# Give the Vector engine's last add its own semaphore, `s_end`, and wait on it before the section's semaphore clear

A Trainium2 kernel in Tile, reviewed for correctness before it was run.

## The reference

~~~python
import numpy as np
def setup_inputs():
    batch, seq, d_model, r = 16, 512, 768, 16
    return {
        "x": np.random.randn(batch, seq, d_model).astype(np.float32),
        "A": np.random.randn(d_model, r).astype(np.float32) * 0.1,
        "B": np.random.randn(r, d_model).astype(np.float32) * 0.1,
        "scale": 0.5,
    }
def reference(x: np.ndarray, A: np.ndarray, B: np.ndarray, scale: float) -> np.ndarray:
    lora = np.matmul(np.matmul(x, A), B)
    return (x + scale * lora).astype(np.float32)
import numpy as _np_drawn
_drawn = setup_inputs
def setup_inputs():
    _np_drawn.random.seed(5108608)
    return _drawn()
~~~

## The kernel before

This version failed with a semaphore race:

~~~text
SemaphoreRace: DVE (I-287) increments semaphore 131:s_sum from 4 to 5 and is not ordered after SP (I-85)'s wait for it >= 4, which can be met by Pool (I-143) (incremented it to 4) and also by this update: on hardware the wait may pass after either.
~~~

~~~python
from contextlib import ExitStack
import concourse.bass as bass
import concourse.tile as tile
from concourse import bass_utils, mybir
from concourse.bass import ds, ts
from concourse._compat import with_exitstack
MM_DT = mybir.dt.float16
PARTS = [8, 8, 16, 16, 16]
GROUP = 8
SUB = 4
APART = 4
SETS, SET = 3, 4
@with_exitstack
def tile_lora_fused_kernel(
    ctx: ExitStack,
    tc: tile.TileContext,
    x: bass.AP,
    A: bass.AP,
    B: bass.AP,
    scale: bass.AP,
    out: bass.AP,
):
    nc = tc.nc
    fp32 = mybir.dt.float32
    P = 128
    Q = 32
    NQ = P // Q
    x2 = x.flatten_outer_dims()
    out2 = out.flatten_outer_dims()
    T, D = x2.shape
    R = A.shape[1]
    NC = D // 64
    NG = sum(PARTS) // GROUP
    PAIRS = GROUP // 2
    assert sum(PARTS) * P == T and NG * GROUP == sum(PARTS)
    sc = float(scale)
    def sb(name, shape, dtype):
        return nc.alloc_sbuf_tensor(name, shape, dtype).ap()
    def ps(name, shape):
        return nc.alloc_psum_tensor(name, shape, fp32).ap()
    ROOM = sum(PARTS[:-1])
    x_all = sb("x_sb", [P, ROOM, D], fp32)
    a_rows = sb("a_rows", [P, 64 * R], fp32)
    a_t = sb("a_t", [P, 2, R, Q], fp32)
    w_one = sb("w_one", [Q, NC, 2, R], MM_DT)
    b_rows = sb("b_rows", [P, D], fp32)
    b_half = sb("b_half", [P, D], MM_DT)
    pick = sb("pick", [P, NQ, Q], MM_DT)
    w_bd = sb("w_bd", [P, NC, 2, P], MM_DT)
    b_mm = sb("b_mm", [P, D], MM_DT)
    xn = sb("xn", [P, GROUP, D], MM_DT)
    xt = sb("xt", [P, GROUP, D], MM_DT)
    y_bd = sb("y_bd", [P, GROUP, P], MM_DT)
    moved = sb("moved", [P, 2, 2, D], fp32)
    lora = [ps(f"lora_ps{i}", [P, 2, D]) for i in range(2)]
    y_ps = ps("ps_yt", [P, GROUP, Q])
    sems = []
    def sem(name):
        sems.append(nc.alloc_semaphore(name))
        return sems[-1]
    parts = []
    where = []
    tok = 0
    for i, S in enumerate(PARTS):
        parts.append(tok)
        where += [(i, s) for s in range(S)]
        tok += S * P
    def memory(t2, i, s, n):
        S = PARTS[i]
        return t2[ds(parts[i], S * P), :].rearrange("(p s) d -> p s d", s=S)[:, ds(s, n), :]
    def held(i, s, n):
        return tiles(where.index((i, s)), n)
    def tiles(t, n):
        return x_all[:, ds(t % ROOM, n), :]
    LOADS = [
        (0, 0, 2), (0, 2, 6), (1, 0, 8), (2, 0, 8), (2, 8, 8), (3, 0, 16), (4, 0, 8), (4, 8, 8)
    ]
    s_load = [sem(f"s_load{k}") for k in range(len(LOADS))]
    def load_of(t):
        i, s = where[t]
        return next(k for k, ld in enumerate(LOADS) if ld[0] == i and ld[1] <= s < ld[1] + ld[2])
    assert SETS * SET == NC
    s_a, s_b = sem("s_a"), sem("s_b")
    s_ready, s_brows, s_pick = sem("s_ready"), sem("s_brows"), sem("s_pick")
    s_w, s_bh, s_bp, s_bm = sem("s_w"), sem("s_bh"), sem("s_bp"), sem("s_bm")
    s_first, s_narrow, s_turned, s_taken = sem("s_first"), sem("s_narrow"), sem("s_turned"), sem("s_taken")
    s_y, s_spread, s_lora = sem("s_y"), sem("s_spread"), sem("s_lora")
    s_free = [sem(f"s_free{p}") for p in range(PAIRS)]
    s_out0, s_out1, s_raise = sem("s_out0"), sem("s_out1"), sem("s_raise")
    s_sum, s_out = tc.alloc_semaphore("s_sum"), tc.alloc_semaphore("s_out")
    MMS = 2 * NC
    STORES = [(0, 0, 8), (1, 0, 8), (2, 0, 16), (3, 0, 16), (4, 0, 16)]
    STORED = [where.index((i, s + n - 1)) // GROUP for i, s, n in STORES]
    section = ExitStack()
    section.enter_context(tc.tile_critical(sync_engine=mybir.EngineType.Pool, no_gpsimd_drain=True))
    def on_sync(e):
        def load(k):
            ld = LOADS[k]
            e.dma_start(out=held(*ld), in_=memory(x2, *ld)).then_inc(s_load[k], 16)
        def summed(k):
            e.wait_ge(s_sum, k + 1)
        def store(k, done):
            st = STORES[k]
            e.dma_start(out=memory(out2, *st), in_=held(*st)).then_inc(done, 16)
        load(0)
        load(1)
        e.wait_ge(s_ready, 1)
        blocks = A.rearrange("(c e) r -> c (e r)", e=64)
        for c in range(SETS):
            e.dma_start(
                out=a_rows[c : SET * SET : SET, :], in_=blocks[ds(c * SET, SET), :]
            ).then_inc(s_a, 16)
        e.wait_ge(s_brows, 1)
        e.dma_start(out=b_rows[0 : R * APART : APART, :], in_=B).then_inc(s_b, 16)
        for k in range(2, len(LOADS) - 2):
            load(k)
        for p in range(2, PAIRS):
            e.sem_inc(s_free[p], 1)
        summed(0)
        summed(1)
        e.wait_ge(s_lora, 2 * PAIRS + 2)
        store(0, s_out0)
        store(1, s_out1)
        e.wait_ge(s_out0, 16)
        load(len(LOADS) - 2)
        e.wait_ge(s_out1, 16)
        load(len(LOADS) - 1)
        for k in range(2, len(STORES) - 1):
            summed(k)
            e.wait_ge(s_raise, STORED[k] + 2)
            if k == 2:
                e.wait_ge(s_narrow, 3 * 6)
            store(k, s_out)
    here = set()
    def narrowed(e, copy, g, first, n=SUB):
        t = g * GROUP + first
        for k in dict.fromkeys(load_of(t + k) for k in range(n)):
            if (e, k) not in here:
                here.add((e, k))
                e.wait_ge(s_load[k], 16)
        if g:
            e.wait_ge(s_taken, g)
        ins = copy(out=xn[:, ds(first, n), :], in_=tiles(t, n))
        ins.then_inc(s_narrow if g else s_first if first else s_a, 1)
    LAST = PAIRS - 1
    def added(e, g):
        xs = tiles(g * GROUP + 2 * LAST, 2)
        e.wait_ge(s_lora, (g + 1) * PAIRS + 2)
        ins = e.tensor_tensor(out=xs, in0=xs, in1=moved[:, g % 2], op=mybir.AluOpType.add)
        if g in STORED:
            ins.then_inc(s_sum, 1)
    def on_gpsimd(e):
        e.memset(a_rows[0:Q], 0.0).then_inc(s_ready, 1)
        e.memset(b_rows, 0.0).then_inc(s_brows, 1)
        e.memset(pick, 0.0).then_inc(s_pick, 1)
        e.memset(w_bd.rearrange("p c k m -> p (c k m)").bitcast(fp32), 0.0)
        e.memset(y_bd.rearrange("p s m -> p (s m)").bitcast(fp32), 0.0).then_inc(s_ready, 1)
        e.wait_ge(s_pick, 1)
        e.affine_select(
            out=pick, in_=pick, compare_op=mybir.AluOpType.not_equal, fill=1.0, base=0,
            pattern=[[0, NQ], [-APART, Q]], channel_multiplier=1,
        ).then_inc(s_pick, 1)
        narrowed(e, e.tensor_copy, 0, 0, SUB // 2)
        e.wait_ge(s_pick, 2)
        e.wait_ge(s_b, 16)
        e.tensor_copy(out=b_half, in_=b_rows).then_inc(s_bh, 1)
        e.wait_ge(s_ready, 3)
        e.tensor_copy(
            out=w_one.rearrange("i (c e) k r -> i c e (k r)", c=SETS),
            in_=a_t[0:Q].rearrange("i k r (e c) -> i c e (k r)", c=SET)[:, 0:SETS, 0:SET, :],
        ).then_inc(s_w, 1)
        e.wait_ge(s_w, 1)
        for b in range(NQ):
            e.tensor_copy(
                out=w_bd[ds(b * Q, Q), :, :, ds(b * Q, R)], in_=w_one
            ).then_inc(s_w, 1)
            e.wait_ge(s_w, b + 2)
        for g in range(1, NG):
            narrowed(e, e.tensor_copy, g, SUB)
            if g > 1:
                added(e, g - 2)
        added(e, NG - 2)
    def on_scalar(e):
        narrowed(e, e.copy, 0, SUB // 2, SUB // 2)
        narrowed(e, e.copy, 0, SUB)
        e.wait_ge(s_bp, 1)
        e.copy(out=b_mm, in_=lora[0][:, 0, :]).then_inc(s_bm, 1)
        for g in range(NG):
            if g + 1 < NG:
                narrowed(e, e.copy, g + 1, 0)
            if g:
                e.wait_ge(s_lora, g * PAIRS)
            else:
                e.wait_ge(s_y, 1)
            for b in range(NQ):
                q = ds(b * Q, Q)
                last = e.mul(out=y_bd[q, :, q], in_=y_ps[q, :, :], mul=sc)
                if b == 0 and g + 1 < NG:
                    last.then_inc(s_narrow, 1)
            last.then_inc(s_spread, 1)
            if g:
                e.copy(out=moved[:, (g - 1) % 2], in_=lora[LAST % 2]).then_inc(s_free[LAST], 1)
    def on_vector(e):
        e.wait_ge(s_a, SETS * 16 + 1)
        e.transpose(
            out=a_t[0:Q].rearrange("i k r c -> i (k r) c"),
            in_=a_rows[0:Q].rearrange("c (i k r) -> c (k r) i", k=2, r=R),
        ).then_inc(s_ready, 1)
        def turned(first, n):
            ts = [v[:, ds(first, n), :].bitcast(fp32) for v in (xt, xn)]
            return e.transpose(out=ts[0], in_=ts[1])
        def summed(g, p):
            xs = tiles(g * GROUP + 2 * p, 2)
            e.wait_ge(s_lora, g * PAIRS + p + 1)
            ins = e.tensor_tensor(out=xs, in0=xs, in1=lora[p % 2], op=mybir.AluOpType.add)
            if p == LAST:
                ins.then_inc(s_sum, 1)
            elif g + 1 < NG or p + 2 < PAIRS:
                ins.then_inc(s_free[p], 1)
        for h in range(2):
            e.wait_ge(s_first, h + 1)
            ins = turned(h * SUB, SUB)
        ins.then_inc(s_turned, 1)
        for g in range(NG):
            if g + 1 < NG:
                e.wait_ge(s_narrow, 3 * (g + 1))
                turned(0, GROUP).then_inc(s_turned, 1)
            for p in range(PAIRS if g + 1 == NG else LAST):
                summed(g, p)
    def on_tensor(e):
        xv = xt.rearrange("p s (c j k) -> p s c j k", c=NC, k=2)
        def projected(first, last):
            for m in range(first, last):
                c, k = divmod(m, 2)
                mm = e.matmul(
                    y_ps, w_bd[:, c, k, :], xv[:, :, c, :, k],
                    start=(m == 0), stop=(m == MMS - 1),
                )
                if m == 0:
                    mm.then_inc(s_turned, -1)
                if m == 1:
                    mm.then_inc(s_taken, 1)
                if m == MMS - 1:
                    mm.then_inc(s_y, 1)
        def raised(p):
            if p == 0:
                e.wait_ge(s_spread, 1)
            free = s_free[(p + 2) % PAIRS]
            e.wait_ge(free, 1)
            t = lora[p % 2]
            mms = []
            for k in range(2):
                for n0, w in ((0, 512), (512, 256)) if k == 0 else ((0, 256), (256, 512)):
                    mms.append(e.matmul(
                        t[:, k, ds(n0, w)], y_bd[:, 2 * p + k, :], b_mm[:, ds(n0, w)],
                        start=True, stop=True,
                    ))
            if p == 0:
                mms[0].then_inc(s_raise, 1)
                mms[2].then_inc(s_spread, -1)
            mms[1].then_inc(free, -1)
            mms[-1].then_inc(s_lora, 1)
        e.wait_ge(s_pick, 2)
        e.wait_ge(s_bh, 1)
        for n0, w in ((0, 512), (512, 256)):
            last = e.matmul(
                lora[0][:, 0, ds(n0, w)], pick.rearrange("p b r -> p (b r)"),
                b_half[:, ds(n0, w)], start=True, stop=True,
            )
        last.then_inc(s_bp, 1)
        e.wait_ge(s_w, 1 + NQ)
        e.wait_ge(s_turned, 1)
        projected(0, MMS)
        e.wait_ge(s_bm, 1)
        with e.Fori(0, NG - 1):
            raised(0)
            raised(1)
            e.wait_ge(s_turned, 1)
            projected(0, MMS)
            raised(2)
            raised(3)
        for p in range(PAIRS):
            raised(p)
    on_sync(nc.sync)
    on_gpsimd(nc.gpsimd)
    on_scalar(nc.scalar)
    on_vector(nc.vector)
    on_tensor(nc.tensor)
    nums = [s.num for s in sems]
    assert nums == list(range(nums[0], nums[0] + len(nums)))
    nc.gpsimd.wait_ge(s_sum, len(STORED))
    nc.gpsimd.sem_clear(range(nums[0], nums[-1] + 1))
    section.close()
    with tc.tile_critical(sync_engine=mybir.EngineType.PE, no_gpsimd_drain=True) as so_far:
        nc.tensor.wait_ge(s_out, (len(STORES) - 3) * 16)
    last = nc.sync.dma_start(out=memory(out2, *STORES[-1]), in_=held(*STORES[-1]))
    tc.add_manual_dep(
        last.ins, so_far.name,
        mybir.DependencyInfo(mybir.DependencyClass.NoSync, mybir.DependencyReason.SCHED_ONLY),
    )
_INS = ['x', 'A', 'B', 'scale']
_OUTS = [((16, 512, 768), 'float32')]
_NUMBERS = {'scale': 0.5}
def kernel(**inputs):
    import numpy as _np
    import concourse.bacc as _bacc
    import concourse.tile as _tile
    from concourse import mybir as _mybir
    from concourse.bass_utils import run_bass_kernel_spmd as _run
    nc = _bacc.Bacc("TRN2", target_bir_lowering=False, num_devices=1)
    arrays, args = {}, []
    for name in _INS:
        if name in _NUMBERS:
            args.append(_NUMBERS[name])
            continue
        a = _np.ascontiguousarray(inputs[name])
        if a.dtype.kind in "iu":
            a = a.astype(_np.int64)
        arrays[f"in_{name}_dram"] = a
        args.append(nc.dram_tensor(f"in_{name}_dram", a.shape, _mybir.dt.from_np(a.dtype), kind="ExternalInput").ap())
    for i, (shape, dtype) in enumerate(_OUTS):
        dt = _mybir.dt.from_np(_np.dtype(dtype))
        args.append(nc.dram_tensor(f"out_{i}_dram", shape, dt, kind="ExternalOutput").ap())
    with _tile.TileContext(nc) as tc:
        tile_lora_fused_kernel(tc, *args)
    r = _run(nc, [arrays], core_ids=[0])
    got = tuple(r.results[0][f"out_{i}_dram"] for i in range(len(_OUTS)))
    return got[0]
~~~

## The change

The kernel computes `x + scale * (x @ A) @ B` over 64 token tiles in eight groups, with hand-placed semaphores inside one critical section. After the change `s_sum` counts only the GpSimd adds that release stores 0 to 3. The Vector engine's final add signals a new semaphore, `s_end`. GpSimd now waits for `s_sum` at 4 and `s_end` at 1 before it clears the section's semaphores and lets the last store go.

~~~diff
--- before.py
+++ after.py
@@ -86,8 +86,9 @@
     s_first, s_narrow, s_turned, s_taken = sem("s_first"), sem("s_narrow"), sem("s_turned"), sem("s_taken")
     s_y, s_spread, s_lora = sem("s_y"), sem("s_spread"), sem("s_lora")
     s_free = [sem(f"s_free{p}") for p in range(PAIRS)]
     s_out0, s_out1, s_raise = sem("s_out0"), sem("s_out1"), sem("s_raise")
+    s_end = sem("s_end")
     s_sum, s_out = tc.alloc_semaphore("s_sum"), tc.alloc_semaphore("s_out")
     MMS = 2 * NC
     STORES = [(0, 0, 8), (1, 0, 8), (2, 0, 16), (3, 0, 16), (4, 0, 16)]
     STORED = [where.index((i, s + n - 1)) // GROUP for i, s, n in STORES]
@@ -213,9 +214,9 @@
             xs = tiles(g * GROUP + 2 * p, 2)
             e.wait_ge(s_lora, g * PAIRS + p + 1)
             ins = e.tensor_tensor(out=xs, in0=xs, in1=lora[p % 2], op=mybir.AluOpType.add)
             if p == LAST:
-                ins.then_inc(s_sum, 1)
+                ins.then_inc(s_end, 1)
             elif g + 1 < NG or p + 2 < PAIRS:
                 ins.then_inc(s_free[p], 1)
         for h in range(2):
             e.wait_ge(s_first, h + 1)
@@ -287,9 +288,10 @@
     on_vector(nc.vector)
     on_tensor(nc.tensor)
     nums = [s.num for s in sems]
     assert nums == list(range(nums[0], nums[0] + len(nums)))
-    nc.gpsimd.wait_ge(s_sum, len(STORED))
+    nc.gpsimd.wait_ge(s_sum, len(STORED) - 1)
+    nc.gpsimd.wait_ge(s_end, 1)
     nc.gpsimd.sem_clear(range(nums[0], nums[-1] + 1))
     section.close()
     with tc.tile_critical(sync_engine=mybir.EngineType.PE, no_gpsimd_drain=True) as so_far:
         nc.tensor.wait_ge(s_out, (len(STORES) - 3) * 16)
~~~

## The check

The check is the build for the chip, then a run in the instruction-level simulator with its race detector on. The run must end, and the outputs must be finite and agree with the reference within bounds. The ways it can end:

A. it passes
B. a data race: two accesses to the same memory (SBUF, PSUM or DRAM) that nothing orders
C. a semaphore race: a wait that different increments can meet, or an increment or clear that is not ordered with a wait and can change what the wait sees
D. deadlock or hang: instructions wait on each other for ever, whether the build finds the cycle, the simulator stops, or the run times out
E. NaN or inf turns up in an output or on the way
F. wrong values: finite, but they differ from the reference by more than the check allows
G. a read of memory that was never written or still holds another tile's data, or an access out of bounds
H. the build refuses the kernel: no space, an operand or instruction that the hardware rules do not allow, or a check of the builder such as low-precision accumulation
I. the chip stops the program with an error

## The review, before the run

**`s_sum`, the reported fault.** `STORED` is [0, 1, 3, 5, 7]. `added(e, g)` runs for g = 0..6, so `if g in STORED` fires at 0, 1, 3 and 5: four increments, all from GpSimd in program order. SP waits for 1, 2, 3, 4 through `summed(k)`, and GpSimd waits for `len(STORED) - 1` = 4. With one incrementing engine, no foreign increment can meet a wait. The reported race is closed.

**`s_end`.** In `summed(g, p)`, p reaches `LAST` only when `g + 1 == NG`, so there is one increment and one wait of 1. It comes from `sem("s_end")`, before the two `tc.alloc_semaphore` calls, so `nums` stays contiguous. The semaphore count is modest (`s_sum` was number 131).

**What the clear must follow.** `sem_clear(range(nums[0], nums[-1] + 1))` zeroes everything made by `sem()`, so every wait on those semaphores must be ordered before it. Engine by engine:
- PE: its last matmul raises `s_lora` to 32. DVE's last add waits for 7*4+3+1 = 32, and `s_end` follows. Ordered.
- ACT: its last work gives `s_spread` and `s_free[3]`, which PE takes in the final `raised(0)` and `raised(1)`. Ordered.
- DVE: `s_end` is on its last instruction. Ordered.
- SP up to `load(len(LOADS) - 1)`: the waits on `s_lora`, `s_out0` and `s_out1` precede load 7. Its `s_load` is consumed before group 7. Ordered.
- SP after that load: `summed(2)`, `e.wait_ge(s_raise, STORED[k] + 2)` for 5, `e.wait_ge(s_narrow, 3 * 6)`, store 2, `summed(3)`, then `s_raise` for 7, store 3. From here SP signals only `s_out`, which is waited on by PE in the second critical section, after the clear.

No path leads from SP's waits on `s_raise` >= 5, `s_narrow` >= 18 and `s_raise` >= 7 to GpSimd's clear. Both semaphores come from `sem()` and lie inside the cleared range. `s_sum` and `s_out` are kept outside it, which is what a late SP wait requires; `s_raise` and `s_narrow` did not get that treatment.

In simulated time SP almost surely passes first. `s_sum` reaches 4 only after `added(5)` saw `s_lora` >= 26, when `s_raise` is already 7. The clear comes later, after `added(6)` and `s_end`. That is timing and not order: a late SP would find 0 and wait for ever. The earlier report came at DVE's last increment, just before the clear, so it could have hidden this one. **These waits against the clear deserve the least trust.**

**Other increments against waits.** `s_narrow` gets three per group, two from ACT and one from GpSimd. The next group's increments sit behind `s_taken`, hence behind DVE's wait. Increments 19 to 21 are not ordered after SP's wait for 18, but they are ordered after the 18th, so passing late is harmless. `s_raise` and `s_lora` have PE as sole incrementer. The `s_free` take-and-return counts balance: in group 7 only pairs 0 and 1 return a token, and `raised(2)` and `raised(3)` take them.

**Data.** Store k needs DVE's three pairs and GpSimd's one. `added(g)` waits for `s_lora` at (g+1)*4+2, which implies DVE finished pair 2 of group g through `s_free[2]`. Tiles 48 to 63 reuse slots 0 to 15 only after `s_out0` and `s_out1`.

A smaller doubt is `added(6)`. It carries no increment and `no_gpsimd_drain=True` removes the drain. The last store therefore relies on GpSimd's section-end signal covering that add. This comes after the clear.

**Numerics and build.** Shapes, PSUM use, fp16 operands and arithmetic are unchanged. No deadlock appears, since both new wait values are reached.

Chances: A 0.26, B 0.06, C 0.59, D 0.03, E 0.01, F 0.02, G 0.01, H 0.01, I 0.01.

Forecast: C.

## The result

The version failed with a semaphore race.

~~~text
SemaphoreRace: Pool (I-395) clears semaphore 118:s_narrow from 21 to 0 and is not ordered after SP (I-83)'s wait for it >= 18, which this update can make false again: on hardware the wait may pass before that, after it, or never.
~~~

## The repair

A later version passed the same check. Against the failing version:

~~~diff
--- before.py
+++ after.py
@@ -132,6 +132,7 @@
             if k == 2:
                 e.wait_ge(s_narrow, 3 * 6)
             store(k, s_out)
+        e.sem_inc(s_end, 1)
     here = set()
     def narrowed(e, copy, g, first, n=SUB):
         t = g * GROUP + first
@@ -148,7 +149,7 @@
         xs = tiles(g * GROUP + 2 * LAST, 2)
         e.wait_ge(s_lora, (g + 1) * PAIRS + 2)
         ins = e.tensor_tensor(out=xs, in0=xs, in1=moved[:, g % 2], op=mybir.AluOpType.add)
-        if g in STORED:
+        if g in STORED or g + 2 == NG:
             ins.then_inc(s_sum, 1)
     def on_gpsimd(e):
         e.memset(a_rows[0:Q], 0.0).then_inc(s_ready, 1)
@@ -289,8 +290,8 @@
     on_tensor(nc.tensor)
     nums = [s.num for s in sems]
     assert nums == list(range(nums[0], nums[0] + len(nums)))
-    nc.gpsimd.wait_ge(s_sum, len(STORED) - 1)
-    nc.gpsimd.wait_ge(s_end, 1)
+    nc.gpsimd.wait_ge(s_sum, len(STORED))
+    nc.gpsimd.wait_ge(s_end, 2)
     nc.gpsimd.sem_clear(range(nums[0], nums[-1] + 1))
     section.close()
     with tc.tile_critical(sync_engine=mybir.EngineType.PE, no_gpsimd_drain=True) as so_far:
~~~

## Which parts matter

Each of these was run through the same check:

- only the part of the repair at lines 135 to 135 (from `here = set()`) of the failing version: failed with a semaphore race ("SemaphoreRace: Pool (I-396) clears semaphore 123:s_lora from 30 to 0 and is not ordered after DVE (I-282)'s wait for it >= 29, which this update can make false again: on hardware the wait may pass before that, after it, or never.")
- only the part of the repair at lines 151 to 151 (from `if g in STORED:`) of the failing version: failed with a semaphore race, as before
- only the part of the repair at lines 292 to 293 (from `nc.gpsimd.wait_ge(s_sum, len(STORED) - 1)`) of the failing version: deadlocked ("DeadlockException: Deadlock detected! / simulate(): machine quiescent with 5 timeline(s) still parked — deadlock: /   core 0 I-394: parked on SemWait { wait: SyncWait { sync_type: semaphore, id: 132, ant_name: Some("s_sum"), wait_mode: sem_ge_imm, wait_value: Some(5), wait_reg: None }, receive_overhead_ns: 8 }")
- the repair without its part at lines 135 to 135 (from `here = set()`) of the failing version: deadlocked ("DeadlockException: Deadlock detected! / simulate(): machine quiescent with 5 timeline(s) still parked — deadlock: /   core 0 I-395: parked on SemWait { wait: SyncWait { sync_type: semaphore, id: 131, ant_name: Some("s_end"), wait_mode: sem_ge_imm, wait_value: Some(2), wait_reg: None }, receive_overhead_ns: 8 }")
- the repair without its part at lines 151 to 151 (from `if g in STORED:`) of the failing version: deadlocked ("DeadlockException: Deadlock detected! / simulate(): machine quiescent with 5 timeline(s) still parked — deadlock: /   core 0 I-395: parked on SemWait { wait: SyncWait { sync_type: semaphore, id: 132, ant_name: Some("s_sum"), wait_mode: sem_ge_imm, wait_value: Some(5), wait_reg: None }, receive_overhead_ns: 8 }")
- the repair without its part at lines 292 to 293 (from `nc.gpsimd.wait_ge(s_sum, len(STORED) - 1)`) of the failing version: failed with a semaphore race ("SemaphoreRace: Pool (I-396) clears semaphore 123:s_lora from 30 to 0 and is not ordered after DVE (I-282)'s wait for it >= 29, which this update can make false again: on hardware the wait may pass before that, after it, or never.")

## Why

**The fault.** GpSimd ends the section with `nc.gpsimd.sem_clear(range(nums[0], nums[-1] + 1))`, which zeroes every semaphore made by `sem()`. One of these is `s_narrow`. SP still uses it late, in its store loop: `e.wait_ge(s_narrow, 3 * 6)`, just before store 2.

After that wait SP issues store 2, waits on `s_sum` and `s_raise`, and issues store 3. Both stores signal only `s_out`, which PE waits for in the second critical section, after the clear.

GpSimd's two conditions for the clear say nothing about SP after its last load. `s_sum` reaches 4 through GpSimd's own adds, and `s_end` reaches 1 through DVE's last add. So no chain of signals leads from SP's wait to the clear.

**The numbers in the message.** `s_narrow` gets three increments for each of groups 1 to 7: two from ACT and one from GpSimd. That is 21, the value from which the tool sees it cleared. The wait for 18 holds at 21, and the clear to 0 makes it false again.

By reading, the version before the change had the same gap, since SP did not signal GpSimd after that wait there either. Its run reported the `s_sum` race instead, at DVE's increment, which comes before the clear.

**What removes it.** The new last line of `on_sync`, `e.sem_inc(s_end, 1)`, together with `nc.gpsimd.wait_ge(s_end, 2)`. SP increments after its last wait in the section, and `s_end` has exactly two increments, one from SP and one from DVE. Reaching 2 therefore needs both engines. This is a real order, not a silenced check. It also covers SP's late waits on `s_raise`, which the message does not name.

The runs show that neither half works alone:
- With the increment but the wait left at 1, SP's increment can meet the wait by itself. The tool then reports that `s_lora` is cleared from 30 and that the clear is not ordered after DVE's wait for 29. DVE signals `s_end` only after `s_lora` reaches 32, so at 30 the increment must have been SP's. The value 29 is `g * PAIRS + p + 1` with g = 7 and p = 0.
- With the wait at 2 but no increment from SP, the run deadlocks with GpSimd parked on `s_end` for 2.

**The `s_sum` part.** `if g in STORED or g + 2 == NG:` makes `added(e, 6)` the fifth increment, and the wait becomes `len(STORED)` = 5. The raised wait needs the fifth increment: without it the run deadlocks on `s_sum` at 5. The fifth increment alone leaves the semaphore race as it was.

By reading, they do not order the clear after SP's wait. What they add is that GpSimd waits for the completion of its last add, whose tiles belong to the last store.

**Not settled.** No run keeps `s_sum` at 4 while using SP's increment and `s_end` at 2. Whether that smaller repair would pass, or whether the last add's missing signal would then be reported, is not run.

## On a chip

Harm is possible: if SP reached its wait after the clear, it would find `s_narrow` at 0 and wait for ever, so stores 2 and 3 and PE's wait on `s_out` would never complete. This rests on the code, on the tool's message ("before that, after it, or never"), and on the Trainium skill's "Trainium Architecture — The Big Picture", which states that engines run their own instruction streams and synchronise only through semaphores. No run shown is on a chip, and in ordinary timing SP would probably pass first.

## The review in hindsight

The forecast was right, and for the right reason. The deciding step was to take each engine's last wait inside the cleared range and look for a signal from it to GpSimd: "No path leads from SP's waits on `s_raise` >= 5, `s_narrow` >= 18 and `s_raise` >= 7 to GpSimd's clear." The tool named the `s_narrow` wait, one of these three. It also helped to separate timing from order, and to note that the earlier report came just before the clear and could hide a second fault.

The review also raised the unsignalled `added(6)` as a smaller doubt. The repair gives that add an increment and a wait, but the run with that increment alone fails with the same semaphore race as before, and no run leaves out just this part, so the doubt is neither confirmed nor refuted.

## What to carry to other kernels

Before a bulk semaphore clear, list for each engine its last wait on any semaphore in the range, and find the signal that carries that wait to the clearing engine. For an engine whose signals after that wait do not reach the clearing engine before the clear, add a completion signal that the clear waits for, or keep the semaphore outside the cleared range.

When several engines signal one end semaphore, wait for the full count: at a lower count one engine's increment can stand in for another's, and at a count above the increments the wait never passes. After one race report is repaired, recheck what comes later in the program, because the first report can hide the next.
